# A change to a kernel

A Trainium2 kernel in raw Bass. Each change is traced through the code before it is run; then its result is given, and at the end why.

## The inputs

From the reference program:

~~~python
D_MODEL = 1024
BATCH = 1
SEQ = 1024
DEPTH = 1
EXPAND = 2
D_INNER = EXPAND * D_MODEL
D_CONV = D_INNER // 2
D_RET = D_INNER - D_CONV
RET_HEADS = 4
RET_QK_DIM = 256
RET_V_DIM = D_RET // RET_HEADS
CONV_WIDTH = 31
CHUNK = 128
ROPE_BASE = 10000.0
NORM_EPS = 1e-6
N_IN = 3 * D_CONV + 2 * RET_HEADS * RET_QK_DIM + 2 * D_RET
_first_inputs = first_inputs
_narrow_inputs = first_inputs
CHUNK_2 = 64
D_MIX = D_MODEL
HEAD_DIM = 64
GROUP_W = D_MIX // 4
A_GROUPS = GROUP_W // HEAD_DIM
A_BLOCK = 128
B_HEADS = GROUP_W // HEAD_DIM
B_PREV_CHUNKS = 8
B_BAND = (B_PREV_CHUNKS + 1) * CHUNK_2
REL_CLIP = 128
C_HEADS = GROUP_W // HEAD_DIM
IDX_HEADS = 8
IDX_DIM = 64
TOPK_MAX = 256
Q_BLOCK = 128
T5_BUCKETS = 32
T5_MAX_DIST = 128
N_MEM = 256
M_HEADS = GROUP_W // HEAD_DIM
DEEPNORM_ALPHA = (2 * DEPTH) ** 0.25
DEEPNORM_BETA = (8 * DEPTH) ** -0.25
LN_EPS = 1e-5
D_IN = sum(SPLITS)
_first_inputs_2 = second_inputs
_narrow_inputs_2 = second_inputs
CHUNK_3 = 64
D_FF = 2816
def setup_inputs(seed=0):
    out = dict(first_inputs(seed))
    for name, value in second_inputs(seed + 1).items():
        if name != "x":
            out[name + "_2"] = value
    for name, value in third_inputs(seed + 2).items():
        if name != "x":
            out[name + "_3"] = value
    return out
def setup_inputs(seed=0):
    import zlib
    import numpy as np
    out = dict(_drawn_inputs(seed))
    spreads = {}
    factors = {}
    for name, (base, spread) in spreads.items():
        noise = np.random.default_rng([zlib.crc32(name.encode()), seed]).standard_normal(out[name].shape)
        drawn = base * np.exp(spread * noise) if base else spread * noise
        out[name] = __import__('jax').numpy.asarray(drawn.astype(out[name].dtype))
    for name, factor in factors.items():
        out[name] = (out[name] * factor).astype(out[name].dtype)
    return out
~~~

## The kernel

This version passes the check below. Parts that the changes do not touch are left out, as marked.

~~~python
from contextlib import ExitStack
import numpy as np
import concourse.bass as bass
from concourse import mybir
F32 = mybir.dt.float32
F32R = mybir.dt.float32r
I32 = mybir.dt.int32
ACT = mybir.ActivationFunctionType
ALU = mybir.AluOpType
AXX = mybir.AxisListType.X
P = 128
S = 1024
D = 1024
KT = D // P
TT = S // P
HALF = 512
CONV_W = 31
PAD = CONV_W - 1
HEADS = 4
RET_DK = 256
# ... lines 21 to 26 left out
FT = D_FF // P
# ... lines 28 to 32 left out
COL = {}
# ... lines 34 to 37 left out
N_COLS = _at
# ... lines 39 to 44 left out
        self.eng, self.sem, self.n = eng, sem, 0
# ... lines 46 to 56 left out
def build(nc, a, out):
    top = ExitStack()
    held = []
    def sem(name):
        held.append(nc.alloc_semaphore(name))
        return held[-1]
# ... lines 63 to 66 left out
    def at(kb, name, shape, dt=F32):
        size = 4 * int(np.prod(shape[1:]))
        assert kb * 1024 + size <= 206 * 1024, (name, kb, size)
        return nc.alloc_sbuf_tensor_at(name, shape, dt, offset=17 * 1024 + int(kb * 1024))
    with top:
        cols = at(0, "cols", [P, N_COLS])
# ... lines 73 to 78 left out
        wt = at(5, "wt", [P, 2, KT, P])
        pair = [top.enter_context(nc.psum_tensor(f"pair{i}", [P, 2, HALF], F32)) for i in range(4)]
        def col(name, i=None, n=1):
            at, count = COL[name]
            return cols[:, at:at + count] if i is None else cols[:, at + i:at + i + n]
        def flat(pr):
            return pr[:, :, :].rearrange("p a b -> p (a b)")
        def half_slot(w, s):
            return w[:, s, 0:4, :].rearrange("p a b -> p (a b)")
# ... lines 88 to 94 left out
        uT = (u_hi, u_lo)
        aT = at(52, "aT", [P, KT, S + PAD])
# ... lines 97 to 113 left out
        glu_w = [sem(f"glu_w{s}") for s in range(2)]
        eps_set, u_hi_ok, u_lo_ok = sem("eps_set"), sem("u_hi_ok"), sem("u_lo_ok")
        with nc.Block() as block:
            @block.sync
            def _(sp):
                sp.dma_start(cols[:], a["cols"]).then_inc(consts_in, 16)
                sp.dma_start(ident[:], a["ident"]).then_inc(consts_in, 16)
                sp.dma_start(adab[:], bcast(a["ada_b"], 0, 3 * D)).then_inc(consts_in, 16)
                for k in range(KT):
                    if k >= 3:
                        sp.wait_ge(ada_used, k - 2)
                    sp.dma_start(ada[:, k % 3, :], a["ada_w"][k * P:(k + 1) * P, :]).then_inc(ada_in[k % 3], 16)
                first_tiles(sp, a["w_conv"], 0, glu_w)
            @block.scalar
            def _(act):
                act.dma_start(x_sb[:], a["x"].rearrange("(t p) d -> p t d", p=P)).then_inc(x_in, 16)
                act.wait_ge(consts_in, 48)
                nc.scalar.activation(cact[:], col("c"), ACT.Silu).then_inc(cact_done, 1)
# ... lines 132 to 139 left out
                nc.scalar.activation(rstd[:], ss[:], ACT.Sqrt, bias=eps6[:], scale=1.0 / D).then_inc(std_done, 1)
                act.wait_ge(diag_done, 1)
                for k in range(KT):
# ... lines 143 to 145 left out
                    nc.scalar.activation(u_raw[:, k % 2, :], flat(pair[(3 + k) % 4]), ACT.Identity,
                                         bias=msum[:, k:k + 1], scale=g1[:, k:k + 1]).then_inc(xt_free, 1)
            @block.vector
            def _(dve):
# ... lines 150 to 167 left out
                nc.vector.tensor_tensor(mod[:, D:2 * D], flat(pair[1]), adab[:, D:2 * D], ALU.add)
                chain.then(nc.vector.tensor_tensor(gate_bc[:], flat(pair[2]), adab[:, 2 * D:3 * D], ALU.add))
                for i in range(16):
                    chain.mark(nc.vector.tensor_tensor_reduce(
                        out=mod[:, i * P:(i + 1) * P], in0=mod[:, i * P:(i + 1) * P],
                        in1=ident[:], scale=1.0, scalar=0.0, op0=ALU.mult, op1=ALU.add,
# ... lines 174 to 177 left out
                for k in range(KT):
# ... lines 179 to 181 left out
                    nc.vector.tensor_tensor(u_lo[:, k, :], u_raw[:, k % 2, :], u_hi[:, k, :].bitcast(F32),
                                            ALU.subtract).then_inc(u_lo_ok, 1)
            @block.tensor
            def _(pe):
                for k in range(KT):
                    pe.wait_ge(cb_done, KT)
                    pe.wait_ge(ada_in[k % 3], 16 * (k // 3 + 1))
                    for n in range(6):
                        last = nc.tensor.matmul(pair[n // 2][:, n % 2, :], cb[:, k, :],
                                                ada[:, k % 3, n * HALF:(n + 1) * HALF],
# ... lines 192 to 206 left out
        def load_tiles(sp, src, first, n, ready, used, base):
            with sp.Fori(0, n // 2) as i:
                for s in range(2):
                    sp.wait_ge(used, i * 2 + (base + s + 1))
                    sp.dma_start(wt[:, s, :, :], src[bass.ds(i * 2 + (first + s), 1), :, :].rearrange(
                        "o p (k c) -> p (o k) c", k=KT)).then_inc(ready[s], 16)
        def multiply_tiles(pe, rhs, n, ready, done, free, base, evac_base, pairs=(0, 1)):
            with pe.Fori(0, n // 2) as i:
                for s in range(2):
                    pe.wait_ge(ready[s], i * 16 + (base // 2 + 1) * 16)
                    pe.wait_ge(free, i * 2 + (evac_base + s + 1))
                    for h in range(2):
                        for k in range(KT):
                            last = nc.tensor.matmul(pair[pairs[s]][:, h, :], wt[:, s, k, :],
                                                    rhs[:, k, h * HALF:(h + 1) * HALF],
                                                    start=(k == 0), stop=(k == KT - 1))
                    last.then_inc(done, 1)
        def split_tiles(pool, parts, n, ready, hi_ok, split, used, base):
            w_hi, w_lo = parts
            with pool.Fori(0, n // 2) as i:
                for s in range(2):
                    pool.wait_ge(ready[s], i * 16 + (base // 2 + 1) * 16)
                    pool.wait_ge(used, i * 2 + (base + s + 1))
                    nc.gpsimd.tensor_tensor(w_hi[:, s, :, :], wt[:, s, :, :],
# ... lines 231 to 233 left out
                    nc.gpsimd.tensor_tensor(w_lo[:, s, :, :], wt[:, s, :, :], w_hi[:, s, :, :].bitcast(F32),
                                            ALU.subtract).then_inc(split, 1)
        def products(bank, w, x, k, n_k, first=True, last=True):
            nc.tensor.matmul(bank, w[0], x[0], start=(first and k == 0), stop=False)
            nc.tensor.matmul(bank, w[0], x[1], start=False, stop=False)
            return nc.tensor.matmul(bank, w[1], x[0], start=False, stop=(last and k == n_k - 1))
        def multiply_split(pe, parts, rhs, n, split, done, free, base, evac_base, pairs=(0, 1)):
            with pe.Fori(0, n // len(pairs)) as i:
                for j, pr in enumerate(pairs):
                    pe.wait_ge(split, i * len(pairs) + (base + j + 3))
                    pe.wait_ge(free, i * len(pairs) + (evac_base + j + 1))
                    for h in range(2):
                        for k in range(KT):
                            last = products(pair[pr][:, h, :], [w[:, j % 2, k, :] for w in parts],
                                            [x[:, k, h * HALF:(h + 1) * HALF] for x in rhs], k, KT)
                    last.then_inc(done, 1)
        def load_rows(sp, src, first, n, ready, split):
            for n in range(first, n):
                if n >= 2:
                    sp.wait_ge(split, n + 1)
                sp.dma_start(half_slot(wt, n % 2), src(n)).then_inc(ready[n % 2], 16)
        def split_rows(pool, parts, n, ready, hi_ok, split, used):
            for n in range(n):
                s = n % 2
                pool.wait_ge(ready[s], 16 * (n // 2 + 1))
                pool.wait_ge(used, n + 1)
                nc.gpsimd.tensor_tensor(half_slot(parts[0], s), half_slot(wt, s),
                                        ones_col[:].broadcast_to([P, HALF]), ALU.mult).then_inc(hi_ok, 1)
                pool.wait_ge(hi_ok, n + 1)
                nc.gpsimd.tensor_tensor(half_slot(parts[1], s), half_slot(wt, s), half_slot(parts[0], s).bitcast(F32),
                                        ALU.subtract).then_inc(split, 1)
        def multiply_rows(pe, parts, x, n, split, used, done, free):
            for n in range(n):
                pe.wait_ge(split, n + 3)
                for t in range(TT):
                    if n >= KT and n % KT == 0:
                        pe.wait_ge(free, (n // KT - 1) * TT + t + 1)
                    last = products(pair[t // 2][:, t % 2, :], [u[:, n % KT, t * P:(t + 1) * P] for u in x],
                                    [half_slot(w, n % 2) for w in parts], n % KT, KT)
                    if n % KT == KT - 1:
                        last.then_inc(done, 1)
                if n % KT == KT - 1:
                    pe.wait_ge(done, (n // KT + 1) * TT)
# ... lines 277 to 424 stand in the diff
                    nc.vector.tensor_tensor(rot2[:], x2, sinT[:], ALU.mult).then_inc(rot_step, 1)
                    dve.wait_ge(rot_step, i * 6 + 1)
                    nc.vector.tensor_tensor(x1, x1, cosT[:], ALU.mult).then_inc(rot_step, 1)
                    dve.wait_ge(rot_step, i * 6 + 2)
                    nc.vector.tensor_tensor(x2, x2, cosT[:], ALU.mult).then_inc(rot_step, 1)
                    dve.wait_ge(rot_step, i * 6 + 3)
# ... lines 431 to 451 stand in the diff
        gate_c = at(181, "gate_c", [P, KT, P])
        state = at(185, "state", [P, HEADS, 2, RET_DK])
        scT = at(193, "scT", [P, HEADS, P])
        ret_mask = at(195, "ret_mask", [P, HEADS, P])
        kd = at(197, "kd", [P, HEADS, RET_DK])
        onorm = at(201, "onorm", [P, HEADS, RET_DK])
        dec = at(205, "dec", [P, 2 * HEADS])
        stat6 = at(205.125, "stat6", [P, HEADS, 6])
        mv = at(205.25, "mv", [P, HEADS, 2])
        rs = at(205.375, "rs", [P, 4, HEADS])
        qk_in = [sem(f"qk_in{s}") for s in range(2)]
        ret_in, gate_in, sc_mm, sc_ok = sem("ret_in"), sem("gate_in"), sem("sc_mm"), sem("sc_ok")
        kt_mm, kd_ok, o_mm, st_mm, st_ok = sem("kt_mm"), sem("kd_ok"), sem("o_mm"), sem("st_mm"), sem("st_ok")
        var_ok, rstd_ok, on_ok, ot_mm, ot_ok, gated = (sem("var_ok"), sem("rstd_ok"), sem("on_ok"), sem("ot_mm"),
                                                       sem("ot_ok"), sem("gated"))
        ret_dve = sem("ret_dve")
        pw_w = [sem(f"pw_w{s}") for s in range(2)]
        gamma = [1.0 - 2.0 ** (-5.0 - h) for h in range(HEADS)]
        with nc.Block() as block:
            @block.sync
            def _(sp):
                sp.dma_start(qk_c[:, 0, :, :], qk[:, :, 0:P].rearrange("k p s -> p k s")).then_inc(qk_in[0], 16)
                sp.dma_start(ret_mask[:], a["ret_mask"]).then_inc(ret_in, 16)
                sp.dma_start(dec[:], a["qk_dec"]).then_inc(ret_in, 16)
                for c in range(TT):
                    if c >= 2:
                        sp.wait_ge(o_mm, c - 1)
                    if c:
                        sp.dma_start(qk_c[:, c % 2, :, :], qk[:, :, c * P:(c + 1) * P].rearrange("k p s -> p k s"))\
                            .then_inc(qk_in[c % 2], 16)
                    if c:
                        sp.wait_ge(gated, c)
                    sp.dma_start(gate_c[:], gates[KT:2 * KT, :, c * P:(c + 1) * P].rearrange("k p s -> p k s"))\
                        .then_inc(gate_in, 16)
                    if c == 1:
                        first_tiles(sp, a["conv_pw"], 0, pw_w)
            @block.tensor
            def _(pe):
# ... lines 490 to 497 left out
                for c in range(TT):
# ... lines 499 to 518 left out
                    for h in range(HEADS):
                        vc = v[:, c, h * RET_DK:(h + 1) * RET_DK]
                        o = pair[2][:, h // 2, h % 2 * RET_DK:(h % 2 + 1) * RET_DK]
# ... lines 522 to 527 left out
                    if c < TT - 1:
                        pe.wait_ge(kd_ok, HEADS * (c + 1))
                        for h in range(HEADS):
                            if h or c:
                                pe.wait_ge(st_ok, HEADS * c + h)
                            for d in range(2):
                                last = nc.tensor.matmul(pair[3][:, 1, d * RET_DK:(d + 1) * RET_DK],
                                                        kd[:, h, d * P:(d + 1) * P], v[:, c, h * RET_DK:(h + 1) * RET_DK],
# ... lines 536 to 539 left out
            def _(act):
                act.wait_ge(ret_in, 32)
                def gains(c):
                    act.wait_ge(ot_mm, c + 1)
                    for j in range(KT):
                        nc.scalar.activation(yrT[:, j, c * P:(c + 1) * P], pair[0][:, j // 4, j % 4 * P:(j % 4 + 1) * P],
                                             ACT.Identity, bias=col("ret_gn_b", j), scale=col("ret_gn_g", j))\
                            .then_inc(ot_ok, 1)
                for c in range(TT):
                    if c < TT - 1:
# ... lines 550 to 552 left out
                        for h in range(HEADS):
                            nc.scalar.activation(kd[:, h, :], pair[1][:, h // 2, h % 2 * RET_DK:(h % 2 + 1) * RET_DK],
                                                 ACT.Copy, scale=dec[:, HEADS + h:HEADS + h + 1]).then_inc(kd_ok, 1)
# ... lines 556 to 597 left out
            def _(pool):
                for c in range(TT):
                    pool.wait_ge(ot_ok, KT * (c + 1))
                    pool.wait_ge(gate_in, 16 * (c + 1))
                    y = yrT[:, :, c * P:(c + 1) * P]
                    nc.gpsimd.tensor_tensor(y, y, gate_c[:], ALU.mult).then_inc(gated, 1)
# ... lines 604 to 617 left out
        with nc.Block() as block:
            @block.sync
            def _(sp):
                load_tiles(sp, a["conv_pw"], 2, KT - 2, pw_w, pw_split, 2)
            @block.gpsimd
            def _(pool):
                pool.sem_inc(pw_split, 2)
                split_tiles(pool, pw_parts, KT, pw_w, pw_hi, pw_split, pw_mm, 0)
            @block.tensor
            def _(pe):
                pe.sem_inc(pw_mm, 2)
# ... lines 629 to 649 left out
            def _(act):
# ... lines 651 to 656 left out
                nc.scalar.activation(inv[:], flat(pair[3]), ACT.Sqrt, bias=eps6[:]).then_inc(std_ok, 1)
                for k in range(KT):
                    act.wait_ge(scaled_ok, k + 1)
                    nc.scalar.activation(cT[:, k, :], cT[:, k, :], ACT.Silu, bias=col("conv_ln_b", k),
                                         scale=col("conv_ln_g", k)).then_inc(act_ok, 1)
                    act.wait_ge(act_ok, k + 1)
                    nc.scalar.activation(c_hi[:, k, :], cT[:, k, :], ACT.Copy).then_inc(c_hi_ok, 1)
# ... lines 664 to 669 left out
            def _(dve):
                dve.sem_inc(pw_out, 2)
                dve.wait_ge(mu_mm, 1)
                for k in range(KT):
                    nc.vector.tensor_tensor(cT[:, k, :], cT[:, k, :], flat(pair[2]), ALU.subtract).then_inc(cent_ok, 1)
# ... lines 675 to 677 left out
                for k in range(KT + 1):
# ... lines 679 to 681 left out
                    if k:
                        dve.wait_ge(c_hi_ok, k)
                        nc.vector.tensor_tensor(c_lo[:, k - 1, :], cT[:, k - 1, :], c_hi[:, k - 1, :].bitcast(F32),
                                                ALU.subtract).then_inc(c_lo_ok, 1)
                with dve.Fori(0, KT // 2) as i:
                    for s in range(2):
                        dve.wait_ge(pw_mm, i * 2 + (s + 3))
                        dve.wait_ge(cg_in[s], i * 16 + 16)
                        nc.vector.tensor_tensor(ycT[:, bass.ds(i * 2 + s, 1), :].rearrange("p o s -> p (o s)"),
                                                flat(pair[s]), cgate[:, s, :], ALU.mult).then_inc(pw_out, 1)
                dve.wait_ge(pw_out, 2 + KT)
        def project_out(tag, lhs, w_tile, w_order, w_loads, res_src, xt, tmp, small, g_bc, b_bc, g_src, b_src, dst,
# ... lines 694 to 708 left out
            with nc.Block() as block:
                @block.sync
                def _(sp):
                    for t in range(ring):
                        sp.dma_start(xt[:, t, :], res_src[t * P:(t + 1) * P, :]).then_inc(res_in[t], 16)
                    for i, (to, src, _) in enumerate(w_loads):
                        sp.dma_start(to, src).then_inc(out_w[i], 16)
                    if prefetch:
                        prefetch(sp)
                    for t in range(TT):
                        sp.wait_ge(h_ok, t + 1)
                        sp.dma_start(dst[t * P:(t + 1) * P, :], xt[:, t % ring, :]).then_inc(h_out, 16)
# ... lines 721 to 763 left out
                def evacuate(act, t):
                    act.wait_ge(tr_mm, t + 1)
                    nc.scalar.activation((hT[0] if parts else hT)[:, :, t * P:(t + 1) * P],
                                         flat(pair[2]).rearrange("p (k s) -> p k s", s=P), ACT.Copy).then_inc(tr_ok, 1)
                @block.scalar
                def _(act):
                    for i, (to, src) in enumerate(vecs):
                        act.dma_start(to[:], bcast(src, 0, D)).then_inc(vec_in, 16)
                    for t in range(TT):
                        if first_norm:
# ... lines 774 to 776 left out
                            nc.scalar.activation(sd, sq_, ACT.Sqrt, bias=eps6[:], scale=1.0 / D).then_inc(norm_sd, 1)
# ... lines 778 to 784 left out
                def _(dve):
                    chain = Count(dve, own)
                    dve.wait_ge(vec_in, 16 * len(vecs))
                    def low_part(t):
                        dve.wait_ge(tr_ok, t + 1)
                        nc.vector.tensor_tensor(hT[1][:, :, t * P:(t + 1) * P],
                                                flat(pair[2]).rearrange("p (k s) -> p k s", s=P),
                                                hT[0][:, :, t * P:(t + 1) * P].bitcast(F32),
                                                ALU.subtract).then_inc(lo_ok, 1)
# ... lines 794 to 872 left out
        with nc.Block() as block:
            @block.sync
            def _(sp):
                load_tiles(sp, a["w_ch2"], chan("iq", 2), 2, ix_w, ix_mm, 2)
                sp.wait_ge(ix_mm, 5)
                sp.dma_start(wt[:, 0, :, :], a["w_ch2"][chan("ik"), :, :].rearrange("p (k c) -> p k c", k=KT))\
                    .then_inc(ix_w[0], 16)
                load_tiles(sp, a["w_ch2"], 0, 16, p2_w, p2_mm, 0)
                load_tiles(sp, a["w_ch2"], 20, 4, p2_w, p2_mm, 16)
            @block.gpsimd
            def _(pool):
                pool.dma_start(w_row[:], a["w_row2"][:, :, NR:N_R2]).then_inc(row_in, 16)
                pool.dma_start(b_row[:], a["b_row2"]).then_inc(row_in, 16)
                pool.dma_start(mem_sb[:], a["mem"].rearrange("(m p) d -> p m d", p=P)).then_inc(mem_in, 16)
                pool.dma_start(w_km[:], a["w_km"].rearrange("o p k -> p o k")).then_inc(mem_in, 16)
                pool.dma_start(w_vm[:], a["w_vm"]).then_inc(mem_in, 16)
                pool.wait_ge(row_mm, TT)
                pool.dma_start(w_row[:], a["w_row2"][:, :, 0:NR]).then_inc(row2_in, 16)
                pool.wait_ge(row2_in, 16)
            @block.tensor
            def _(pe):
# ... lines 894 to 908 left out
                pe.sem_inc(ix_mm, 2)
# ... lines 910 to 918 left out
                pe.sem_inc(p2_mm, 2)
# ... lines 920 to 955 left out
            def _(act):
                def row_evacuation(step, n):
                    for t in range(TT):
                        j = step * TT + t
                        act.wait_ge(row_mm, j + 1)
                        nc.scalar.activation(row2[:, t, n * NR:(n + 1) * NR], pair[2 + j % 4 // 2][:, j % 2, 0:NR],
                                             ACT.Copy).then_inc(row_ok, 1)
                act.sem_inc(ix_out, 2)
                act.wait_ge(bq_ok, 1)
                for i in range(5):
                    o = chan("iq", i) if i < 4 else chan("ik")
                    act.wait_ge(ix_mm, i + 3)
                    nc.scalar.activation(chT[:, o, :], flat(pair[i % 2]), ACT.Identity, bias=col("b_in_2", o),
                                         scale=0.125 if i < 4 else 1.0).then_inc(ix_out, 1)
                row_evacuation(0, 1)
                for n, (t, g) in enumerate(logits):
# ... lines 972 to 975 left out
                    nc.scalar.activation(relu[:, n % 2, 0:w], flat(pair[n % 4])[:, 0:w], ACT.Relu).then_inc(relu_ok, 1)
                row_evacuation(1, 0)
                for m in range(2):
                    act.wait_ge(memT_mm, m + 1)
                    nc.scalar.activation(memT[:, :, m * P:(m + 1) * P],
                                         flat(pair[m]).rearrange("p (k s) -> p k s", s=P), ACT.Copy).then_inc(memT_ok, 1)
                for i in range(4):
                    act.wait_ge(kv_mm, i + 1)
                    nc.scalar.activation((kmT if i < 2 else vm)[:, i % 2, :], pair[2 + i // 2][:, i % 2, 0:MEM],
                                         ACT.Copy).then_inc(kv_ok, 1)
                act.wait_ge(acc_ok, len(logits))
                act.sem_inc(p2_out, 2)
                n = 0
                for name, count, func, scale in groups:
                    for i in range(count):
                        o = chan(name, i)
                        act.wait_ge(p2_mm, n + 3)
                        nc.scalar.activation(chT[:, o, :], flat(pair[n % 2]), func, bias=col("b_in_2", o),
                                             scale=scale).then_inc(p2_out, 1)
                        n += 1
            @block.vector
            def _(dve):
# ... lines 998 to 1020 left out
                done = 1
                for t in range(2, TT, 2):
                    pairs = [(topv[:, 8 * i:8 * i + 8], choice[:, SC_AT[t + i]:SC_AT[t + i] + (t + i + 1) * P])
                             for i in range(2)]
                    for n in range(TOPK // 8):
                        for best, sc in pairs:
                            if n:
                                dve.wait_ge(top_step, done - 1)
                            nc.vector.max(best, sc).then_inc(top_step, 1)
                            done += 1
                        for best, sc in pairs:
                            dve.wait_ge(top_step, done - 1)
# ... lines 1033 to 1035 left out
                    for _, sc in pairs:
                        dve.wait_ge(top_step, done - 1)
# ... lines 1038 to 1052 left out
            def _(sp):
                sp.dma_start(wsT[:], a["a_wsT"]).then_inc(a_in, 16)
                sp.dma_start(a_g_bc[:], bcast(a["a_ln_g"], 0, MEM)).then_inc(a_in, 16)
                sp.dma_start(a_b_bc[:], bcast(a["a_ln_b"], 0, MEM)).then_inc(a_in, 16)
                sp.dma_start(a_row[:], a["a_bs"]).then_inc(a_in, 16)
            @block.scalar
            def _(act):
                nc.scalar.activation(row2[:, :, 0:MEM], row2[:, :, 0:MEM], ACT.Gelu_apprx_tanh).then_inc(a_gelu, 1)
                act.wait_ge(a_mv, 1)
                nc.scalar.activation(sda, mva[:, :, 1], ACT.Sqrt, bias=eps5[:]).then_inc(a_sd, 1)
# ... lines 1063 to 1091 left out
            def _(pe):
                pe.wait_ge(ws_ok, 1)
                for c in range(2):
                    for t in range(TT):
                        pe.wait_ge(a_v_ok, t + 1)
                        for i in range(2):
                            g = 2 * c + i
                            o = pair[c][64 * i:64 * i + 64, t // 4, t % 4 * P:(t % 4 + 1) * P]
                            nc.tensor.matmul(o, ones_row[:, 0:64], a_row[:, g * P:(g + 1) * P], start=True, stop=False)
                            last = nc.tensor.matmul(o, row2[:, t, g * 64:(g + 1) * 64], wsT[:, g, :], start=False,
                                                    stop=True)
                        last.then_inc(a_mm, 1)
        def attention(tag, groups, s_ring, pt_ring, o_sb, small, loads, prefetch=None):
# ... lines 1105 to 1113 left out
            with nc.Block() as block:
                @block.sync
                def _(sp):
                    for to, src in loads[0]:
                        sp.dma_start(to, src).then_inc(bias_in, 16)
                    if prefetch:
                        prefetch(sp)
                @block.tensor
                def _(pe):
                    for n in range(n_items + 9):
                        if n < n_items:
                            g, t, h = items[n]
                            first, tiles = g["span"](t)
# ... lines 1127 to 1147 left out
                        if 0 <= m < n_items:
                            g, t, h = items[m]
                            u = m // 4
                            first, tiles = g["span"](t)
# ... lines 1152 to 1167 left out
                def _(act):
                    for n in range(n_items + 2):
                        if n < n_items:
# ... lines 1171 to 1175 left out
                            src = s_ring[:, n % 3, 0:w] if g["bias"] else flat(pair[n % 2])[:, 0:w]
# ... lines 1177 to 1179 left out
                        if 0 <= m < n_items:
# ... lines 1181 to 1184 left out
                            nc.scalar.activation(pt_ring[:, m % 2, 0:w], flat(pair[2])[:, 0:w], ACT.Copy).then_inc(pt_ok, 1)
# ... lines 1186 to 1293 left out
        with nc.Block() as block:
            @block.sync
            def _(sp):
                load_rows(sp, w_i, 2, KT, p3_w, p3_split)
                load_tiles(sp, a["w_ch3"], 0, 2 * KT, p3_w, p3_split, KT)
            @block.gpsimd
            def _(pool):
                pool.dma_start(masks[:], a["levels"]).then_inc(c3_in, 16)
                pool.dma_start(pool_inv[:], a["pool_inv"]).then_inc(c3_in, 16)
                pool.dma_start(pool_w[:], a["pool_w"]).then_inc(c3_in, 16)
                pool.sem_inc(p3_split, 2)
                split_rows(pool, p3_parts, KT, p3_w, p3_hi, p3_split, p3_mm)
                split_tiles(pool, p3_parts, 2 * KT, p3_w, p3_hi, p3_split, p3_mm, KT)
                pool.wait_ge(c3_in, 48)
            @block.tensor
            def _(pe):
                pe.sem_inc(p3_mm, 2)
                multiply_rows(pe, p3_parts, h3T, KT, p3_split, p3_mm, i_mm, i_out)
                pe.wait_ge(i_out, 4)
                multiply_split(pe, p3_parts, h3T, 2 * KT, p3_split, p3_mm, p3_out, KT, 0)
            @block.scalar
            def _(act):
                act.sem_inc(p3_out, 2)
                for t in range(TT):
                    act.wait_ge(i_mm, t + 1)
                    nc.scalar.activation(vi[:, t, :], pair[t // 2][:, t % 2, :], ACT.Copy).then_inc(i_out, 1)
# ... lines 1320 to 1377 left out
        with nc.Block() as block:
# ... lines 1379 to 1394 left out
            def _(act):
                for h in range(HEADS):
                    f = p3[:, FT3 + h, :]
                    act.wait_ge(pre_dve, 3 + 2 * (h + 1))
                    nc.scalar.activation(f, f, ACT.Ln).then_inc(pre_act, 1)
                for g in range(4):
                    act.wait_ge(pool_mm, g + 1)
                    nc.scalar.activation(y3T[:, g, :], flat(pair[g]), ACT.Copy, scale=col("pool_scale", g)).then_inc(pool_ok, 1)
            @block.tensor
            def _(pe):
                for g in range(4):
                    for h in range(2):
                        last = nc.tensor.matmul(pair[g][:, h, :], pool_w[:, g, :], p3[:, g, h * HALF:(h + 1) * HALF],
                                                start=True, stop=True)
                    last.then_inc(pool_mm, 1)
        with nc.Block() as block:
            @block.vector
            def _(dve):
                def merge(n):
                    h, kind = items[n]
# ... lines 1415 to 1421 left out
                    nc.vector.copy_predicated(score[:, h, :].rearrange("p (c s) -> p c s", s=P), m_,
                                              flat(pair[n % 4]).rearrange("p (c s) -> p c s", s=P)).then_inc(merged, 1)
                for n in range(len(items) + 3):
                    if n < len(items) and has_diff(items[n][1]):
                        h, kind = items[n]
# ... lines 1427 to 1436 left out
                    if 1 <= n <= len(items) and has_exp(items[n - 1][1]) and items[n - 1][1] != "end":
                        h, kind = items[n - 1]
# ... lines 1439 to 1451 left out
            def _(pool):
                for n, (h, kind) in enumerate(items):
                    if not has_diff(kind):
                        continue
                    pool.wait_ge(exp_ok, upto(n, has_exp))
                    if n >= 2 and upto(n - 2, has_mm):
                        pool.wait_ge(lv_mm, upto(n - 2, has_mm))
                    nc.gpsimd.tensor_tensor(ke[:, n % 2, :], kT3[:, h, :], dec_e[:, n % 2, :], ALU.mult).then_inc(ke_ok, 1)
            @block.scalar
            def _(act):
                def rows(n):
                    h, kind = items[n]
# ... lines 1464 to 1466 left out
                for n in range(len(items) + 2):
                    if n < len(items):
                        h, kind = items[n]
# ... lines 1470 to 1520 left out
            def _(sp):
                for k in (4, 6):
                    sp.dma_start(w_o3[:, k:k + 2, :], a["w_out3"][:, k:k + 2, :]).then_inc(wo3_early, 16)
# ... lines 1524 to 1613 left out
        with nc.Block() as block:
            @block.sync
            def _(sp):
                load_tiles(sp, a["w_up"], 2, 2 * FT - 2, up_w, up_split, 2)
                sp.wait_ge(up_split, 2 + 2 * FT)
                for n in range(2):
                    sp.dma_start(wt[:, n, :, :], a["w_down"][:, n, :].rearrange("p (k c) -> p k c", k=KT))\
                        .then_inc(dn_w[n], 16)
            @block.gpsimd
            def _(pool):
                pool.sem_inc(up_split, 2)
                split_tiles(pool, up_parts, 2 * FT, up_w, up_hi, up_split, up_mm, 0)
            @block.tensor
            def _(pe):
                pe.sem_inc(up_mm, 2)
                multiply_split(pe, up_parts, h4T, 2 * FT, up_split, up_mm, up_free, 0, 0, pairs=(0, 1, 2, 3))
            @block.scalar
            def _(act):
                w0, b0 = COL["conv_w_3"][0], COL["conv_b_3"][0]
                act.sem_inc(gelu_ok, 1)
                with act.Fori(0, FT // 2) as i:
                    for j in range(4):
                        act.wait_ge(up_mm, i * 4 + (j + 3))
                        act.wait_ge(g_ok, i * 2 + (j // 2 + 1))
                        nc.scalar.activation(ua[:, j, :], flat(pair[j]), ACT.Identity,
                                             bias=cols[:, bass.ds(i * 4 + (b0 + j), 1)],
                                             scale=cols[:, bass.ds(i * 4 + (w0 + 4 * FT + j), 1)]).then_inc(lin_ok, 1)
# ... lines 1641 to 1858 left out
        "w_conv": tiled(conv), "w_ch1": tiled(np.concatenate([w1[:, 2 * D:5 * D], w1[:, 6 * D:7 * D]], 1)),
        "w_v1": rows(w1[:, 5 * D:6 * D]), "conv_pw": tiled(x["conv_pw"][0]), "w_out": rows(x["w_out"][0]),
# ... lines 1861 to 1886 left out
~~~

## The check

Each version is built for the chip and then run in the instruction-level simulator with its race detector on. The run must end, and the outputs must be finite and agree with the reference within bounds. A version can fail by a data race, a semaphore race, a deadlock, NaN or inf, wrong values, a read of memory that it has not written, or a refusal by the build. The simulator fills memory that was never written with NaN and refuses most reads of bytes that still belong to an earlier tile. The race detector takes semaphore waits and drains, with what follows from them, as order. Queue order serves between TensorE's matmuls and transposes, except in the row-tile case below; on another engine it does not order a compute instruction's write after an earlier compute instruction's read, whatever the distance. It also counts as data races, when nothing orders them, two engines on one PSUM bank and 32-partition quadrant, reads included; two matmuls from different row tiles of one tiling mode into one bank and quadrant; and two Pool instructions in which different Q7 cores both read or both write the same 16 partitions, the cores being counted from each operand's start partition. A wait on an engine's compute instruction covers its earlier compute instructions. Most reads of SBUF or PSUM bytes last written under another tensor's name are refused, padding included.

## Change 1, to the kernel above

~~~diff
--- before.py
+++ after.py
@@ -277,148 +277,172 @@
                     pe.sem_inc(used, 1)
                 else:
                     last.then_inc(used, 1)
-        sig = at(101, "sig", [P, S])
-        w_parts = (at(85, "w_hi", [P, 2, KT, P], F32R), at(93, "w_lo", [P, 2, KT, P], F32R))
-        glu_hi, glu_split = sem("glu_hi"), sem("glu_split")
-        pr_w, pr_split = [sem(f"pr_w{s}") for s in range(2)], sem("pr_split")
-        def w_v(n):
-            return a["w_v1"][:, n % KT, n // KT * HALF:(n // KT + 1) * HALF]
-        glu_mm, glu_sig, glu_out = sem("glu_mm"), sem("glu_sig"), sem("glu_out")
-        sig_free = sem("sig_free")
+        w_parts = (at(185, "w_hi", [P, 2, KT, P], F32R), at(193, "w_lo", [P, 2, KT, P], F32R))
+        cosT = at(85, "cosT", [P, S])
+        sinT = at(89, "sinT", [P, S])
+        rot1 = at(93, "rot1", [P, S])
+        rot2 = at(97, "rot2", [P, S])
+        qk_st = at(101, "qk_st", [P, 4, S])
+        v = at(149, "v", [P, TT, D])
+        conv_acc = at(181, "conv_acc", [P, S])
+        sig = at(201, "sig", [P, S])
+        gates = nc.dram_tensor("gates", (2 * KT, P, S), F32, kind="Internal").ap()
+        qk = nc.dram_tensor("qk", (2 * KT, P, S), F32, kind="Internal").ap()
+        job_hi, job_lo, job_mm, evac = sem("job_hi"), sem("job_lo"), sem("job_mm"), sem("evac")
+        v_mm, trig_in, rot_step, qk_out = sem("v_mm"), sem("trig_in"), sem("rot_step"), sem("qk_out")
+        sig_ok, gate_ok, spilled, conv_step = sem("sig_ok"), sem("gate_ok"), sem("spilled"), sem("conv_step")
+        GLU, QK, VR, GT1 = 2 * KT, 2 * KT, 2 * KT, 2 * KT
+        V0 = GLU + QK
+        G0 = V0 + VR
+        N_JOBS = G0 + GT1
+        def is_row(n):
+            return V0 <= n < G0
+        def tile_of(n):
+            if n < GLU:
+                return a["w_conv"], n
+            if n < V0:
+                return a["w_ch1"], KT + n - GLU
+            m = n - G0
+            return a["w_ch1"], m if m < KT else 2 * KT + m
+        def whole(w, s):
+            return w[:, s, :, :].rearrange("p k c -> p (k c)")
+        def slot_view(w, n):
+            return half_slot(w, n % 2) if is_row(n) else whole(w, n % 2)
+        def pair_of(n):
+            return pair[n % 4]
+        def evacs(n):
+            if n < GLU:
+                return n // 2 + 1
+            if n < V0:
+                return KT + n - GLU + 1
+            if n < G0:
+                return KT + QK + TT * ((n - V0 + 1) // KT)
+            return KT + QK + 2 * TT + n - G0 + 1
         with nc.Block() as block:
             @block.sync
             def _(sp):
-                load_tiles(sp, a["w_conv"], 2, 2 * KT - 2, glu_w, glu_split, 2)
-                sp.wait_ge(glu_split, 2 + 2 * KT)
-                load_rows(sp, w_v, 0, 2, pr_w, pr_split)
+                for n in range(2, N_JOBS):
+                    sp.wait_ge(job_lo, n - 1)
+                    if is_row(n):
+                        m = n - V0
+                        src = a["w_v1"][:, m % KT, m // KT * HALF:(m // KT + 1) * HALF]
+                    else:
+                        t, i = tile_of(n)
+                        src = t[i, :, :]
+                    sp.dma_start(slot_view(wt, n), src).then_inc(glu_w[n % 2], 16)
+                    i = (n - 6 - GLU) // 2
+                    if n >= GLU + 6 and n % 2 == 0 and i < KT:
+                        sp.wait_ge(rot_step, 6 * i + 6)
+                        sp.dma_start(qk[2 * i:2 * i + 2, :, :].rearrange("o p s -> p o s"),
+                                     qk_st[:, 2 * (i % 2):2 * (i % 2) + 2, :]).then_inc(qk_out, 16)
             @block.gpsimd
             def _(pool):
-                pool.sem_inc(glu_split, 2)
-                split_tiles(pool, w_parts, 2 * KT, glu_w, glu_hi, glu_split, glu_mm, 0)
+                for n in range(N_JOBS):
+                    pool.wait_ge(job_hi, n + 1)
+                    nc.gpsimd.tensor_tensor(slot_view(w_parts[1], n), slot_view(wt, n),
+                                            slot_view(w_parts[0], n).bitcast(F32), ALU.subtract).then_inc(job_lo, 1)
             @block.tensor
             def _(pe):
-                pe.sem_inc(glu_mm, 2)
-                def tile(i, s, first):
-                    pe.wait_ge(glu_split, 3 + s if first else i * 2 + (5 + s))
-                    if not first:
-                        pe.wait_ge(glu_sig if s == 0 else glu_out, i + 1)
+                for n in range(N_JOBS):
+                    pe.wait_ge(job_lo, n + 1)
+                    if is_row(n):
+                        m = n - V0
+                        for t in range(TT):
+                            if m == 0:
+                                pe.wait_ge(evac, evacs(V0 - 4 + t // 2))
+                            if m == KT:
+                                pe.wait_ge(evac, evacs(V0 - 1) + t + 1)
+                            last = products(pair[t // 2][:, t % 2, :], [u[:, m % KT, t * P:(t + 1) * P] for u in uT],
+                                            [half_slot(w, n % 2) for w in w_parts], m % KT, KT)
+                            if m % KT == KT - 1:
+                                last.then_inc(v_mm, 1)
+                        if m % KT == KT - 1:
+                            pe.wait_ge(v_mm, (m // KT + 1) * TT)
+                            pe.sem_inc(job_mm, 1)
+                        else:
+                            last.then_inc(job_mm, 1)
+                        continue
+                    if G0 <= n < G0 + 4:
+                        pe.wait_ge(evac, evacs(V0 + KT - 1) + 2 * (n % 4) + 2)
+                    elif n >= 4:
+                        pe.wait_ge(evac, evacs(n - 4))
                     for h in range(2):
                         for k in range(KT):
-                            last = products(pair[s][:, h, :], [w[:, s, k, :] for w in w_parts],
+                            last = products(pair_of(n)[:, h, :], [w[:, n % 2, k, :] for w in w_parts],
                                             [x[:, k, h * HALF:(h + 1) * HALF] for x in uT], k, KT)
-                    last.then_inc(glu_mm, 1)
-                for s in range(2):
-                    tile(0, s, True)
-                with pe.Fori(0, KT - 1) as i:
-                    for s in range(2):
-                        tile(i, s, False)
+                    last.then_inc(job_mm, 1)
             @block.scalar
             def _(act):
-                with act.Fori(0, KT) as i:
-                    act.wait_ge(glu_mm, i * 2 + 3)
-                    act.wait_ge(sig_free, i + 1)
-                    nc.scalar.activation(sig[:], flat(pair[0]), ACT.Sigmoid).then_inc(glu_sig, 1)
-            @block.vector
-            def _(dve):
-                nc.vector.memset(aT[:, :, 0:PAD], 0.0)
-                dve.sem_inc(sig_free, 1)
-                with dve.Fori(0, KT) as i:
-                    dve.wait_ge(glu_sig, i + 1)
-                    dve.wait_ge(glu_mm, i * 2 + 4)
-                    nc.vector.tensor_tensor(aT[:, bass.ds(i, 1), PAD:], flat(pair[1]), sig[:],
-                                            ALU.mult).then_inc(glu_out, 1)
-                    dve.wait_ge(glu_out, i + 1)
-                    dve.sem_inc(sig_free, 1)
-        v = at(149, "v", [P, TT, D])
-        qk_st = at(101, "qk_st", [P, 4, S])
-        conv_acc = at(181, "conv_acc", [P, S])
-        stage = at(185, "stage", [P, S])
-        cosT = at(189, "cosT", [P, S])
-        sinT = at(193, "sinT", [P, S])
-        rot1 = at(197, "rot1", [P, S])
-        rot2 = at(201, "rot2", [P, S])
-        gates = nc.dram_tensor("gates", (2 * KT, P, S), F32, kind="Internal").ap()
-        qk = nc.dram_tensor("qk", (2 * KT, P, S), F32, kind="Internal").ap()
-        v_mm, v_out, trig_in, qk_ok, qk_out = sem("v_mm"), sem("v_out"), sem("trig_in"), sem("qk_ok"), sem("qk_out")
-        pr_mm, pr_out, spilled, pr_hi = sem("pr_mm"), sem("pr_out"), sem("spilled"), sem("pr_hi")
-        conv_step, rot_step = sem("conv_step"), sem("rot_step")
-        NV = 2 * KT
-        order = [(0, 8), (24, 8), (8, 8), (16, 8)]
-        with nc.Block() as block:
-            @block.sync
-            def _(sp):
-                load_rows(sp, w_v, 2, NV, pr_w, pr_split)
-                n = NV
-                for first, count in order:
-                    load_tiles(sp, a["w_ch1"], first, count, pr_w, pr_split, n)
-                    n += count
-            @block.gpsimd
-            def _(pool):
-                pool.sem_inc(pr_split, 2)
-                split_rows(pool, w_parts, NV, pr_w, pr_hi, pr_split, pr_mm)
-                split_tiles(pool, w_parts, 4 * KT, pr_w, pr_hi, pr_split, pr_mm, NV)
-            @block.tensor
-            def _(pe):
-                pe.sem_inc(pr_mm, 2)
-                multiply_rows(pe, w_parts, uT, NV, pr_split, pr_mm, v_mm, v_out)
-                pe.wait_ge(v_out, 2 * TT)
-                n = NV
-                for first, count in order:
-                    multiply_split(pe, w_parts, uT, count, pr_split, pr_mm, pr_out, n, n - NV)
-                    n += count
-            @block.scalar
-            def _(act):
+                def high_part(n):
+                    act.wait_ge(glu_w[n % 2], 16 * (n // 2 + 1))
+                    if n >= 2:
+                        act.wait_ge(job_mm, n - 1)
+                    nc.scalar.activation(slot_view(w_parts[0], n), slot_view(wt, n), ACT.Copy).then_inc(job_hi, 1)
                 act.dma_start(cosT[:], a["cosT"]).then_inc(trig_in, 16)
                 act.dma_start(sinT[:], a["sinT"]).then_inc(trig_in, 16)
-                act.sem_inc(pr_out, 2)
-                for j in range(2 * TT):
-                    act.wait_ge(v_mm, j + 1)
-                    nc.scalar.activation(v[:, j % TT, j // TT * HALF:(j // TT + 1) * HALF],
-                                         pair[j % TT // 2][:, j % 2, :], ACT.Copy).then_inc(v_out, 1)
-                with act.Fori(0, KT) as i:
-                    for s in range(2):
-                        act.wait_ge(pr_mm, i * 2 + (NV + s + 3))
-                        nc.scalar.activation(stage[:], flat(pair[s]), ACT.Silu).then_inc(pr_out, 1)
-                        act.wait_ge(pr_out, i * 2 + (s + 3))
-                        act.dma_start(gates[bass.ds(i * 2 + s, 1), :, :].rearrange("o p s -> p (o s)"),
-                                      stage[:]).then_inc(spilled, 16)
-                        act.wait_ge(spilled, i * 32 + (16 * s + 16))
-                def spill(i):
-                    act.wait_ge(rot_step, 6 * i + 6)
-                    act.dma_start(qk[2 * i:2 * i + 2, :, :].rearrange("o p s -> p o s"),
-                                  qk_st[:, 2 * (i % 2):2 * (i % 2) + 2, :]).then_inc(qk_out, 16)
-                for i in range(KT):
-                    for s in range(2):
-                        act.wait_ge(pr_mm, 2 * i + (NV + 2 * KT + s + 3))
+                high_part(0)
+                high_part(1)
+                for n in range(N_JOBS):
+                    if n < GLU:
+                        act.wait_ge(job_mm, n + 1)
+                        if n % 2 == 0:
+                            i = n // 2
+                            if i:
+                                act.wait_ge(evac, i)
+                            nc.scalar.activation(sig[:], flat(pair_of(n)), ACT.Sigmoid).then_inc(sig_ok, 1)
+                    elif n < V0:
+                        i, s = divmod(n - GLU, 2)
+                        act.wait_ge(job_mm, n + 1)
+                        if n == GLU:
+                            act.wait_ge(evac, KT)
                         if i >= 2:
                             act.wait_ge(qk_out, 16 * (i - 1))
-                        nc.scalar.activation(qk_st[:, 2 * (i % 2) + s, :], flat(pair[s]), ACT.Copy,
-                                             scale=1.0 if i < KT // 2 else RET_DK ** -0.5).then_inc(pr_out, 1)
-                    if i:
-                        spill(i - 1)
-                spill(KT - 1)
-                act.wait_ge(qk_out, 16 * KT)
+                        nc.scalar.activation(qk_st[:, 2 * (i % 2) + s, :], flat(pair_of(n)), ACT.Copy,
+                                             scale=1.0 if i < KT // 2 else RET_DK ** -0.5).then_inc(evac, 1)
+                    elif n < G0:
+                        m = n - V0
+                        if m % KT == KT - 1:
+                            for t in range(TT):
+                                act.wait_ge(v_mm, m // KT * TT + t + 1)
+                                nc.scalar.activation(v[:, t, m // KT * HALF:(m // KT + 1) * HALF],
+                                                     pair[t // 2][:, t % 2, :], ACT.Copy).then_inc(evac, 1)
+                    else:
+                        m = n - G0
+                        act.wait_ge(job_mm, n + 1)
+                        if m < 4:
+                            act.wait_ge(qk_out, 16 * KT)
+                        else:
+                            act.wait_ge(spilled, 16 * (m - 3))
+                        nc.scalar.activation(qk_st[:, m % 4, :], flat(pair_of(n)), ACT.Silu).then_inc(evac, 1)
+                        act.wait_ge(evac, evacs(n))
+                        act.dma_start(gates[m, :, :], qk_st[:, m % 4, :]).then_inc(spilled, 16)
+                    if n + 2 < N_JOBS:
+                        high_part(n + 2)
+                act.wait_ge(spilled, 16 * 2 * KT)
             @block.vector
             def _(dve):
                 wcol, bcol = COL["conv_w"][0], COL["conv_b"][0]
-                N_TAP = 2 * CONV_W
-                def tap(i, j):
-                    for n, lo in enumerate((HALF, 0)):
-                        done = i * N_TAP + (2 * j + n)
-                        x = aT[:, bass.ds(i, 1), lo + j:lo + j + HALF].rearrange("p o s -> p (o s)")
+                taps = [(i, j, n) for i in range(KT) for j in range(CONV_W) for n in range(2)]
+                at_tap = [0]
+                def half_taps(count):
+                    for i, j, n in taps[at_tap[0]:at_tap[0] + count]:
+                        done = (i * CONV_W + j) * 2 + n
+                        lo = (HALF, 0)[n]
+                        x = aT[:, i, lo + j:lo + j + HALF]
                         acc = conv_acc[:, lo:lo + HALF]
-                        w = cols[:, bass.ds(i * CONV_W + (wcol + j), 1)]
+                        w = cols[:, wcol + i * CONV_W + j:wcol + i * CONV_W + j + 1]
+                        if done >= 2:
+                            dve.wait_ge(conv_step, done - 1)
                         if j == 0:
-                            nc.vector.tensor_scalar(acc, x, w, cols[:, bass.ds(i + bcol, 1)], ALU.mult,
+                            nc.vector.tensor_scalar(acc, x, w, cols[:, bcol + i:bcol + i + 1], ALU.mult,
                                                     ALU.add).then_inc(conv_step, 1)
                             continue
-                        dve.wait_ge(conv_step, done - 1)
-                        dst = acc if j < CONV_W - 1 else \
-                            aT[:, bass.ds(i, 1), PAD + lo:PAD + lo + HALF].rearrange("p o s -> p (o s)")
+                        dst = acc if j < CONV_W - 1 else aT[:, i, PAD + lo:PAD + lo + HALF]
                         nc.vector.scalar_tensor_tensor(dst, x, w, acc, ALU.mult, ALU.add).then_inc(conv_step, 1)
+                    at_tap[0] = min(at_tap[0] + count, len(taps))
                 def rotate(i):
                     x1, x2 = qk_st[:, 2 * (i % 2), :], qk_st[:, 2 * (i % 2) + 1, :]
-                    dve.wait_ge(pr_out, i * 2 + (2 + 2 * KT + 2))
+                    dve.wait_ge(evac, KT + 2 * i + 2)
                     if i:
                         dve.wait_ge(rot_step, i * 6)
                     nc.vector.tensor_tensor(rot1[:], x1, sinT[:], ALU.mult).then_inc(rot_step, 1)
@@ -431,21 +455,22 @@
                     nc.vector.tensor_tensor(x1, x1, rot2[:], ALU.subtract).then_inc(rot_step, 1)
                     dve.wait_ge(rot_step, i * 6 + 4)
                     nc.vector.tensor_tensor(x2, x2, rot1[:], ALU.add).then_inc(rot_step, 1)
-                looped = 6
-                with dve.Fori(0, looped) as i:
-                    for j in range(CONV_W):
-                        tap(i, j)
-                    dve.wait_ge(conv_step, i * N_TAP + N_TAP)
+                nc.vector.memset(aT[:, :, 0:PAD], 0.0).then_inc(gate_ok, 1)
+                dve.wait_ge(gate_ok, 1)
+                for i in range(KT):
+                    dve.wait_ge(sig_ok, i + 1)
+                    dve.wait_ge(job_mm, 2 * i + 2)
+                    nc.vector.tensor_tensor(aT[:, i, PAD:], flat(pair_of(2 * i + 1)), sig[:],
+                                            ALU.mult).then_inc(evac, 1)
+                    dve.wait_ge(evac, i + 1)
+                    if i < KT - 1:
+                        half_taps(22)
                 dve.wait_ge(trig_in, 32)
-                taps = [(i, j) for i in range(looped, KT) for j in range(CONV_W)]
-                share = -(-len(taps) // KT)
                 for i in range(KT):
-                    for n, (k, j) in enumerate(taps[i * share:(i + 1) * share]):
-                        if j == 0:
-                            dve.wait_ge(conv_step, k * N_TAP)
-                        tap(k, j)
                     rotate(i)
-                dve.wait_ge(conv_step, KT * N_TAP)
+                    half_taps(16)
+                half_taps(len(taps))
+                dve.wait_ge(conv_step, len(taps))
                 dve.wait_ge(rot_step, 6 * KT)
         yrT = at(20, "yrT", [P, KT, S])
         qk_c = at(85, "qk_c", [P, 2, 2 * KT, P])
~~~

### Trace

1. The diff, hunk by hunk.
   - Layout: w_hi/w_lo move to 185/193, cosT, sinT, rot1, rot2 to 85..101, qk_st stays at 101..117, v at 149, conv_acc at 181, sig at 201. The stage buffer goes.
   - Semaphores: job_hi, job_lo, job_mm, evac, sig_ok, gate_ok are new. qk_out, spilled, rot_step, conv_step, v_mm, trig_in keep their names. glu_w carries every weight load.
   - Two blocks become one with 64 jobs: GLU 0..15, QK 16..31, V rows 32..47, gates 48..63.
   - SP loads weights and spills qk; Pool makes low parts; PE uses `pair[n % 4]`; ACT makes high parts, evacuates and spills gates.
   - DVE gates, convolves in `half_taps`, and rotates.

2. Space and names. w_lo ends at 201, sig at 205, rot2 at 101, qk_st at 117, v at 181, conv_acc at 185; none overlap, and aT (8·1054·4 = 33728 bytes from 52 KiB) ends below 85. The old phases used 85..117 and 149..205, so uT lies outside. Each new buffer is written under its own name before it is read. This closes.

3. Weight slots. Load n waits `job_lo, n - 1`, so jobs 0..n-2 have both parts made. `high_part(n)` waits glu_w 16·(n//2+1) and `job_mm, n - 1`, so job n-2 has finished reading w_hi and w_lo. Pool waits `job_hi, n + 1` and inherits both. For n=2: job_lo 1, glu_w[0] 32, job_mm 1. For n=48: job_mm 47, which follows job 46. Loads n and n+2 on one slot cannot be outstanding together. No fault.

4. Does a PSUM pair get overwritten early? PE job 4 waits evacs(0)=1; gate 0 itself waited for sig_ok 1, so both readers of pairs 0 and 1 are covered. Job 16 waits evacs(12)=7, job 20 waits 9. Row m=0 waits evacs(28..31)=21..24. Row m=8 waits 24+t+1. Job 48 waits 32+2=34, job 51 waits 40, job 52 waits 41. Each count matches the last reader of its banks. ACT reads even pairs and DVE odd ones in GLU, so no shared bank.

5. Can evac be met by the wrong engine? DVE supplies 1..8; ACT does `if n == GLU: act.wait_ge(evac, KT)` before its own first increment, so the two sources are ordered. job_mm comes partly from `pe.sem_inc(job_mm, 1)`, but after a v_mm wait for all eight tiles. Closed.

6. Sigmoid and gate: ACT waits evac i before rewriting sig; DVE waits sig_ok i+1 and job_mm 2i+2. Taps follow `dve.wait_ge(evac, i + 1)` and the memset is waited through gate_ok. After gate 6, 154 half-taps are done, which reaches channel 2 only. Tap d waits d-1 completions, thus tap d-2. Tap 60 writes aT 542..1053, and tap 61 reads and writes 30..541: disjoint. Tap 62 rewrites the upper half of conv_acc after tap 60 is complete. Total 8·31·2 = 496; 154+128 leaves 214, which `half_taps(len(taps))` finishes. It holds.

7. Rotation: rotate(i) waits evac 8+2i+2, the count of job 17+2i. Its internal waits cover rot1/rot2 and x1/x2, and trig_in 32 covers the tables. Correct.

8. qk spills: do two share qk_out while a wait looks for one? Spill i is issued at SP n=2i+22 after job_lo 2i+21, hence after high_part(2i+20). ACT issues that at the end of iteration 2i+18, QK index i+1, after waiting qk_out 16·i. For i=1: job_lo 23, high_part(22), iteration 20, qk_out 16. So spill 0 has landed before spill 1 leaves. i=6 follows qk_out 96. Spills 6 and 7 may overlap, but the remaining wait is for the full 128. This closes through a long chain.

9. Deadlock? ACT iteration 20 needs spill 0, issued at SP n=22 after job_lo 21; high_part(20) was issued in iteration 18. Rotate(0) needs evac 10, from iteration 17. Spill 7 sits at SP n=36 and needs evac 24 from iteration 31, whose loads are already issued. Row m=8 waits copies which ACT makes in iteration 39. Nothing circular.

10. Mapping: QK tiles 8..23, gate tiles 0..7 then 24..31 into gates[0..15], as the old order gave. The views `slot_view` have 512 columns for rows and 1024 for tiles on both sides of each DMA. ACT reads SBUF and PSUM and Pool touches SBUF only. Values agree.

11. Gate spills. The old code did `act.wait_ge(spilled, i * 32 + (16 * s + 16))` directly after each DMA, one outstanding. The new code has
   `act.wait_ge(spilled, 16 * (m - 3))` only for m≥4, then Silu into `qk_st[:, m % 4, :]`, then `act.dma_start(gates[m, :, :], ...).then_inc(spilled, 16)`.
   Trips: m=0..3 wait only qk_out 128. Their DMAs 0..3 all issue with no wait on spilled. m=4 waits spilled ≥ 16 and overwrites slot 0, which DMA 0 reads. m=5 waits 32 for slot 1; m=15 waits 192 with DMAs 12..14 possibly outstanding.

12. Does anything else order DMA 0 before DMAs 1..3? Between them ACT waits job_mm, evac and, inside high_part, glu_w and job_mm. Those depend on weight loads, Pool and PE; PE job 52 waits evac 41, which is Silu 0 and not its DMA. No wait in the chain touches spilled. The Trainium skill (DMA: Bandwidth & Descriptors) states that two DMAs in flight sharing one semaphore can meet a wait with the later one's early engine completions, and that completion is not FIFO per issuing engine. So sixteen at m=4 can be composed of increments of DMAs 0..3, while slot 0 is still being read.

13. Weighing. Slots, PSUM, evac, qk_out, convolution and rotation close. The open item is spilled: up to four DMAs on one semaphore with an intermediate threshold. The ambiguous wait exists on the dependency graph whatever the timing, since no order separates the increments. The same place also exposes a write over qk_st under a DMA read, but the wait nominally covers that, so a semaphore race is expected as the first complaint, with a data race as the alternative wording.

Verdict before the run: it fails with a semaphore race (chance of passing: 10 in 100).

### Result

The version failed with a semaphore race.

~~~text
SemaphoreRace: Activation (I-3772) waits for semaphore $131 spilled >= 16, which can be met by Activation (I-3742) (incremented it to 16) and also by Activation (I-3766) (incremented it to 64): on hardware the wait may pass after either.
~~~

## Trying a fix

Steps 11 and 12 found this fault: I-3772 is the wait for `spilled` >= 16 at m=4, I-3742 is DMA 0 (to 16) and I-3766 is DMA 3 (to 64). Each `qk_st` slot needs its own semaphore, which keeps four spills in flight.

~~~diff
--- before.py
+++ after.py
@@ -291,5 +291,6 @@
         job_hi, job_lo, job_mm, evac = sem("job_hi"), sem("job_lo"), sem("job_mm"), sem("evac")
         v_mm, trig_in, rot_step, qk_out = sem("v_mm"), sem("trig_in"), sem("rot_step"), sem("qk_out")
-        sig_ok, gate_ok, spilled, conv_step = sem("sig_ok"), sem("gate_ok"), sem("spilled"), sem("conv_step")
+        sig_ok, gate_ok, conv_step = sem("sig_ok"), sem("gate_ok"), sem("conv_step")
+        spilled = [sem(f"spilled{s}") for s in range(4)]
         GLU, QK, VR, GT1 = 2 * KT, 2 * KT, 2 * KT, 2 * KT
         V0 = GLU + QK
@@ -413,11 +414,12 @@
                             act.wait_ge(qk_out, 16 * KT)
                         else:
-                            act.wait_ge(spilled, 16 * (m - 3))
+                            act.wait_ge(spilled[m % 4], 16 * (m // 4))
                         nc.scalar.activation(qk_st[:, m % 4, :], flat(pair_of(n)), ACT.Silu).then_inc(evac, 1)
                         act.wait_ge(evac, evacs(n))
-                        act.dma_start(gates[m, :, :], qk_st[:, m % 4, :]).then_inc(spilled, 16)
+                        act.dma_start(gates[m, :, :], qk_st[:, m % 4, :]).then_inc(spilled[m % 4], 16)
                     if n + 2 < N_JOBS:
                         high_part(n + 2)
-                act.wait_ge(spilled, 16 * 2 * KT)
+                for s in range(4):
+                    act.wait_ge(spilled[s], 16 * (2 * KT // 4))
             @block.vector
             def _(dve):
~~~

Before Silu m the wait on `spilled[m % 4]` counts every spill of that slot up to m-4, so one DMA per semaphore is outstanding and the slot is free. The end waits 64 on each of four. Three semaphores are added, fewer than change 1 removed. The remaining risk is a left-out use of `spilled` or a second fault behind this one; the other counts, recounted, hold, so a pass is likely. Chance of passing: 85 in 100.

The patched version passed the check.

The pass confirms that one semaphore per `qk_st` slot removes the ambiguous wait, and it brings out no second fault; the patched version was not run on a chip. The patch cures the fault and gives up nothing of the change: four gate spills can still be in flight. No left-out use of `spilled` stood in the way. No other printed place needs the same mending.

## Why change 1 failed

The deciding rule is on the Trainium skill's DMA page: the engines of a DMA finish independently, so with two DMAs in flight on one semaphore, early completions of the later one can fill the earlier one's count. Before the change, the wait for `spilled` directly after each DMA kept one in flight.

A chip would be exposed too: Silu 4 could overwrite `qk_st[:, 0, :]` while a lagging engine still reads it, putting wrong data in `gates`. The page reports stale data from such sharing; for this kernel it is not run.

The trace in hindsight. Steps 11 and 12 decided it, and they hold. The recount of step 8 holds too: spill 6 follows the wait for `qk_out` 96, so the repeated wait for 96 in iteration 31 is safe although spill 6 may then be in flight. Spills 6 and 7 can overlap, but the next wait asks for all 128. In step 2, the placement of uT itself is on left-out lines; that it lies outside follows from the version before the change, which passes while it writes those ranges with uT still in use. The failing run stops at its race and settles none of the closings on PSUM, taps and deadlock; the patched version leaves those waits alone and passes, which bears them out under the check.

To carry over. When a change drops the wait after each DMA so that a ring of buffers can have several in flight, check each wait for a partial count on a semaphore that those DMAs share: every increment that it does not count must be ordered after the wait or after the increments that it counts. One semaphore per in-flight slot, as the DMA page asks, gives this when a slot's next DMA follows the wait for its last one.
